# A change to a kernel

A Trainium2 kernel in raw Bass. Each change is traced through the code before it is run; then its result is given, and at the end why.

## The inputs

From the reference program:

~~~python
D_MODEL = 1024
BATCH = 1
SEQ = 512
DEPTH = 2
HEAD_DIM = 64
RET_HEADS = 4
RET_DK = 64
RET_DV = 128
DIL_HEADS = 4
SB_HEADS = 4
MIX_WIDTH = RET_HEADS * RET_DV + DIL_HEADS * HEAD_DIM + SB_HEADS * HEAD_DIM
IN_SIZES = (RET_HEADS * RET_DK, RET_HEADS * RET_DK, RET_HEADS * RET_DV, RET_HEADS * RET_DV,
            DIL_HEADS * HEAD_DIM, DIL_HEADS * HEAD_DIM, DIL_HEADS * HEAD_DIM,
            SB_HEADS * HEAD_DIM, SB_HEADS * HEAD_DIM, SB_HEADS * HEAD_DIM)
IN_WIDTH = sum(IN_SIZES)
D_FF = 2816
BLOCK = 128
RET_CHUNK = 128
WINDOWS = (128, 512, 2048)
DILATIONS = (1, 4, 16)
ROPE_THETA = 10000.0
ALPHA = (2.0 * DEPTH) ** 0.25
BETA = (8.0 * DEPTH) ** -0.25
LN_EPS = 1e-5
GN_EPS = 1e-6
FFN_RES = 0.5
N_MOD = 9
ROT_DIM = HEAD_DIM // 4
ROPE_THETA_2 = 500000.0
A_HEADS = (D_MODEL // 2) // (2 * HEAD_DIM)
B_HEADS = (D_MODEL // 2) // HEAD_DIM
KV_LORA = D_MODEL // 4
IDX_HEADS = 4
IDX_DIM = 64
TOPK_MAX = 256
QBLOCK = 128
C_WIDTH = D_MODEL // 2
CONV_W = 3
def setup_inputs(seed=0):
    out = dict(first_inputs(seed))
    for name, value in second_inputs(seed + 1).items():
        if name != "x":
            out[name + "_2"] = value
    return out
def setup_inputs(seed=0):
    import zlib
    import numpy as np
    out = dict(_drawn_inputs(seed))
    spreads = {}
    factors = {'g_xattn_2': 8.0,
     'g_mem_2': 5.845,
     'gq_x_2': 8.0,
     'gk_x_2': 8.0,
     'lam_q1_2': 6.734,
     'lam_q2_2': 6.533,
     'g_kv_b_2': 5.274,
     'gq_b_2': 8.0,
     'gk_b_2': 8.0,
     'g_kidx_2': 3.614,
     'pool_scale_2': 3.533}
    for name, (base, spread) in spreads.items():
        noise = np.random.default_rng([zlib.crc32(name.encode()), seed]).standard_normal(out[name].shape)
        drawn = base * np.exp(spread * noise) if base else spread * noise
        out[name] = __import__('jax').numpy.asarray(drawn.astype(out[name].dtype))
    for name, factor in factors.items():
        out[name] = (out[name] * factor).astype(out[name].dtype)
    return out
~~~

## The kernel

This version passes the check below. Parts that the changes do not touch are left out, as marked.

~~~python
from contextlib import ExitStack
import numpy as np
import concourse.bass as bass
from concourse import mybir
F32 = mybir.dt.float32
F32R = mybir.dt.float32r
I32 = mybir.dt.int32
ALU = mybir.AluOpType
ACT = mybir.ActivationFunctionType
AXX = mybir.AxisListType.X
P = 128
S = 512
# ... lines 13 to 42 left out
        self.i, self.after = i, after
class Ring:
    def __init__(self, ids):
        self.ids, self.after, self.busy, self.n = list(ids), {}, set(), 0
    def spare(self):
        return len(self.ids) - len(self.busy)
    def take(self, among=None):
        for _ in self.ids:
            i = self.ids[self.n % len(self.ids)]
            self.n += 1
            if i not in self.busy and (among is None or i in among):
                self.busy.add(i)
                return Use(i, self.after.get(i))
        assert False, "no buffer is free"
    def free(self, use, *events):
        self.busy.discard(use.i)
        self.after[use.i] = list(events)
# ... lines 60 to 64 left out
        self.sid, self.s, self.free, self.acc = sid, s, free, None
class Plan:
    def __init__(self, stream):
        self.steps = []
        self.stream, self.order = stream, []
        self.banks, self.held = Ring(range(6)), Ring((6, 7))
# ... lines 71 to 76 left out
        self.bg, self.active, self.depth, self.reserve = [], [], 6, 0
        self.pace, self.rest, self.burst = 1, 0, 1
# ... lines 79 to 82 left out
    def add(self, step, *args):
        self.steps.append((step, args))
# ... lines 85 to 106 left out
    def take(self, name, idx, raw=False, ada=True, late=False):
        j = self.taken
        self.taken += 1
        self.order.append((name, idx, raw, late))
        if raw:
            return Chunk(j, None)
        if self.stream:
            assert self.stream[j] == (name, idx, raw, late)
            done = 0
            for i in range(j, min(len(self.stream), j + NS)):
                if self.stream[i][2]:
                    continue
                done += i > j
                if done > NW - 1:
                    break
                if i >= self.nsplit:
                    self.add("low", *self.split(i))
                    self.nsplit = i + 1
        self.due += self.rate if ada else 0
        if self.due >= 1:
            self.due -= 1
            self.ada()
        return Chunk(j, self.place.get(j, 0))
# ... lines 130 to 275 left out
    def toks(self, ch, kt, nc, tiles, x, ver, c0=0, n=None):
# ... lines 277 to 279 left out
        for i in tiles:
            self.add("mmt", self.pid, ch, kt, nc, i, tiles, c0, n, b, x, ver)
# ... lines 282 to 312 left out
    def late(self, norm, names, wide=(P, P), total=None):
        sid, s, out = norm.sid, norm.s, []
        su, uv, var = self.small.take(), self.held.take(), self.held.take()
# ... lines 316 to 341 left out
        for n, after in ((1, ("ln.fold", sid, 8)), (5, ("ln.fold", sid, 9)), (6, ("ln.fold", sid, 7))):
# ... lines 343 to 356 left out
        self.held.free(var, ("rs.v", sid))
# ... lines 358 to 373 left out
        self.held.free(uv, ("uv.out", sid, 1))
# ... lines 375 to 382 left out
    def root(self, total, done):
        rid = self.new()
        yield
        st, y = self.held.take(), self.yr.take()
# ... lines 387 to 389 left out
        self.held.free(st, ("rs.v", rid))
# ... lines 391 to 421 left out
    def rms_norm(self, name, l, total, meanwhile=None):
        rid, low = self.new(), None
        st, y = self.held.take(), self.yr.take()
# ... lines 425 to 427 left out
        self.held.free(st, ("rs.v", rid))
# ... lines 429 to 443 left out
        total, after, rb = (self.new(), []), None, []
# ... lines 445 to 528 left out
        after = self.norm(*nxt) if nxt else None
# ... lines 530 to 549 left out
    def tick(self):
        while self.bg and callable(self.bg[0]) and self.bg[0]():
            self.bg.pop(0)
        self.rest = max(self.rest - 1, 0)
        for _ in range(self.burst):
            if (not self.bg or callable(self.bg[0]) or len(self.active) >= self.depth or self.rest
                    or self.tmp.spare() < self.reserve):
                break
            self.active.append(self.bg.pop(0))
        else:
            self.rest = self.pace
        self.active = [u for u in self.active if next(u, "end") != "end"]
    def until(self, ready):
        while not ready():
            self.tick()
    def pipeline(self, units=()):
        self.bg.extend(units)
        while self.bg or self.active:
            self.tick()
    def first_mixer(self, l, norm):
        extra = [("xm", i) for i in range(3)]
        gates = [("xg", i) for i in range(4)]
        sb_done, dil_done, out_done, ropes, rooted, parted = [], [], {}, [], [], []
        def proj(idx, key):
            ch = self.take("w_in", l * 12 + idx, ada=False)
            for t in range(2):
                b, pid = self.feat(ch, 8, 256, t, "h", hv, turn=False)
                self.add("m_copy", l, key, t, pid, b)
                self.banks.free(b, ("m.p", l, key, t))
                self.tick()
            self.release(ch, ("proj", pid))
        def tproj(idx, key, c0):
            ch = self.take("w_in", l * 12 + idx, ada=False)
            for i in (0, 2):
                b, pid = self.toks(ch, 8, 256, [i, i + 1], "h", hv)
                self.add("m_tcopy", l, key, i, c0, pid, b)
                self.banks.free(b, ("m.v", l, key, c0, i))
                if key == "rv":
                    self.active.append(centred(i, c0))
            self.release(ch, ("proj", pid))
            return ("proj", pid)
        def centred(i, c0):
            yield
            self.add("m_center", l, i, c0)
        def roped(key, kind):
            for t in range(2):
                yield
                b, q = self.banks.take(), self.tmp.take()
                self.add("m_rope", l, key, t, kind, b, q)
                self.banks.free(b, ("m.sin", l, key, t))
                self.tmp.free(q, ("m.r", l, key, t))
            ropes.append(key)
        def sb_unit(pr, j, cell):
            z, q = [], []
            for c in range(2):
                z.append(self.banks.take())
                q.append(self.tmp.take())
            self.add("sb_z", l, pr, j, z, q)
            yield
            for c in range(2):
                self.banks.free(z[c], ("sb.a", l, pr, j, c))
            self.add("sb_keep", l, pr, j, z, q)
            yield
            yield
            b = []
            for c in range(2):
                b.append(self.banks.take())
                self.banks.free(b[c], ("sb.d", l, pr, j, c))
            self.add("sb_sum", l, pr, j, b, q)
            yield
            if not cell:
                cell.append(self.held.take())
            self.add("sb_mask", l, pr, j, q)
            yield
            self.add("sb_av", l, pr, j, cell[0], q)
            for c in range(2):
                self.tmp.free(q[c], ("sb.o", l, pr, j, c))
            if j == 0:
                self.held.free(cell[0], ("sb.kept", l, pr))
                sb_done.append(pr)
        def sb_units():
            for pr in range(2):
                cell = []
                for j in (3, 2, 1, 0):
                    yield sb_unit(pr, j, cell)
        def ret_unit(pr, j, cells):
            b, q = [], []
            for c in range(2):
                b.append(self.banks.take())
                q.append(self.tmp.take())
                self.banks.free(b[c], ("ret.d", l, 2 * pr + c, j))
            self.add("ret_s", l, pr, j, b, q)
# ... lines 642 to 652 stand in the diff
            st2 = self.held.take()
            prev = None
            for h in range(5):
                if h < 4:
                    q = self.tmp.take()
                    self.add("ret_sq", l, h, q)
                if prev is not None:
                    self.add("ret_var", l, h - 1, st2, prev)
                    self.tmp.free(prev, ("ret.var", l, h - 1))
                prev = q
                if h % 2:
                    yield
            y = self.yr.take()
            self.add("ret_rs", l, st2, y)
            self.held.free(st2, ("rs.v", "ret%d" % l))
            rooted.append(y)
            yield
            yield
            for h in range(4):
                b = self.banks.take()
                self.add("ret_out", l, h, y, b)
                self.banks.free(b, ("ret.out", l, h))
                self.add("m_part", l, h, h % 2, self.hv, self.hfree)
                parted.append(h)
                if h % 2:
                    yield
            self.yr.free(y, ("ret.sp2", l, 3))
        def ret_units():
            for pr in range(2):
                cells = []
                for j in range(4):
                    yield ret_unit(pr, j, cells)
            yield ret_norm()
        def pacing(pace, burst, depth):
            self.pace, self.burst, self.depth = pace, burst, depth
            return True
        def dil_units():
            for pr in range(2):
                cell = []
                for i in range(4):
                    for c in range(2):
                        yield self.attend("dil", l, 2 * pr + c, i, (i + 1) * P, cell, i == 3 and c == 1, None, dil_done)
        one, two, free = self.late(norm, (("w_in", l * 12 + 9), ("w_in", l * 12 + 10)))
        for key, tiles in (("sq", one), ("sk", two)):
            for t, (q, pid, su, col) in enumerate(tiles):
                self.add("m_late", l, key, t, pid, q, su, col)
                self.tmp.free(q, ("m.p", l, key, t))
        self.small.free(su, ("m.p", l, "sk", 1))
        hv = self.hv
        for i in extra + gates:
            self.tmp.after[i] = [free]
# ... lines 704 to 722 stand in the diff
            ch = self.take("w_in", l * 12 + 4 + c, ada=False)
            for t in range(2):
                b, pid = self.feat(ch, 8, 256, t, "h", hv, turn=False)
                self.until(lambda: ("xg", 2 * c + t) not in self.tmp.busy)
                self.add("m_gate", l, 2 * c + t, pid, b, self.tmp.after[("xg", 2 * c + t)])
                self.banks.free(b, ("m.g", l, 2 * c + t))
                self.tick()
            self.release(ch, ("proj", pid))
        self.hfree = ("proj", pid)
        self.hv += 1
        self.until(lambda: len(dil_done) == 2)
        order = (6, 7, 4, 5, 0, 1, 2, 3)
        for i, n in enumerate(order[:4]):
            self.add("m_part", l, n, i % 2, self.hv, self.hfree)
        self.until(lambda: rooted)
        self.tmp.ids = [i for i in self.tmp.ids if i not in extra]
        gate = self.gate(l, 5, 1.0)
        norm = self.project_out("w_out", l * 4, 8, 256, "h", self.hv, gate, "ln", order,
                                (l, 1, (l, 6, 7), None), ready=lambda n: n in parted or n >= 4)
        self.pace, self.burst, self.depth = 1, 1, 6
        self.small.free(gate[0], ("x", NT - 1, self.xv[NT - 1]))
        return norm
    def attend(self, kind, l, h, i, n, cell, last, free=None, done=None):
        u = (kind, l, h, i)
        b, q, sm = self.banks.take(), self.tmp.take(), self.small.take()
        self.add("at_score", u, n, b, q, sm)
        self.banks.free(b, ("at.x", u) if kind == "x" else ("at.m", u))
        if kind == "b":
            yield
        self.add("at_exp", u, n, b, q, sm)
        yield
        self.add("at_norm", u, n, q, sm)
        self.small.free(sm, ("at.n", u))
        yield
        b, p = self.banks.take(), self.tmp.take()
        self.add("at_turn", u, n, b, q, p)
        self.tmp.free(q, ("at.t", u))
        self.banks.free(b, ("at.p", u))
        yield
        yield
        if not cell:
            cell.append(self.held.take())
        self.add("at_av", u, n, p, cell[0], last, self.hv, free or self.hfree)
        self.tmp.free(p, ("at.o", u))
        if last:
            o = cell[0]
            if kind == "x":
                self.held.free(o, ("o.lo", l, h), ("o.hi", l, h))
            elif kind == "dil":
                self.held.free(o, ("dil.kept", l, h // 2))
                done.append(h // 2)
            else:
                self.held.free(o, ("h.lo", self.hv, 4 + h // 2), ("h.hi", self.hv, 4 + h // 2))
    def rope_tables(self):
        self.add("pos_load", self.hv)
        for _ in range(24):
            yield
        self.add("pos_cast")
        yield
        b = self.banks.take()
        self.add("pos_mm", b)
        yield
        self.add("pos_angle", b)
        self.banks.free(b, ("pos.ang",))
        for r in range(2):
            for i in range(4):
                self.add("pos_turn", r, i)
                yield
            self.add("pos_sin", r)
            yield
        s, b = self.small.take(), self.banks.take()
        self.add("lam", s, b)
        self.banks.free(b, ("lam.e",))
        self.small.free(s, ("lam",))
    def even_mixer(self, norm):
        extra = [("xe", 0), ("xe", 1)] + [("xc", k) for k in range(5)]
        pend = []
        st = {"n": 0, "ev": [], "free": None}
        done, spare = {}, []
        def flush():
# ... lines 803 to 829 left out
        def root(total):
# ... lines 831 to 833 left out
            rid, y, b, sq = self.new(), self.yr.take(), self.held.take(), self.squares(*total)
# ... lines 835 to 838 left out
            self.held.free(b, ("ew",))
# ... lines 840 to 879 left out
        one, two, free = self.late(norm, (("w_kiwi", 0), ("w_in_e", 7)), (P, 4), total)
# ... lines 881 to 884 left out
        self.reserve, self.depth = 3, 7
# ... lines 886 to 912 left out
        self.bg.append(lambda: "ew" in done)
        self.bg.append(group(0, 2, [("ki", 0)]))
        self.bg.append(lambda: ("ki", 0) in done)
        def index():
            for i in (1, 2, 3):
# ... lines 918 to 924 left out
                if i == 3:
                    for k in range(3):
                        self.tmp.after["xq", k] = [("ix.r", 3, c) for c in range(4)]
                        spare.append(("xq", k))
                    self.tmp.ids += spare
# ... lines 930 to 937 left out
        self.bg.append(index())
# ... lines 939 to 943 left out
        for c in range(2):
            ch = self.take("w_in_e", 8 + c)
            for i in (0, 2):
# ... lines 947 to 952 left out
                self.bg.append(group(1, 16, [(key, n) for key in ("qa", "ka") for n in range(4)],
# ... lines 954 to 956 left out
        def a_unit(h, i, cell):
# ... lines 958 to 978 left out
            if not cell:
                cell.append(self.held.take())
            self.add("ea_av", h, i, p, cell[0])
            self.tmp.free(p, ("ea.o", h, i))
            if i == 3:
                self.held.free(cell[0], ("ea.kept", h))
                o_done.append(h)
        def a_units():
            for h in range(4):
                cell = []
                yield lambda h=h: ("ka", h) in done
                for i in range(4):
                    yield a_unit(h, i, cell)
        self.bg.extend(a_units())
        proj(6, "ckv", 0, 0)
        sq, pend[:] = list(pend), []
        held = []
        def compressed():
# ... lines 997 to 1010 left out
            held.extend(qs)
# ... lines 1012 to 1014 left out
        self.until(lambda: held)
        self.hv += 1
        for k, q in enumerate(held):
# ... lines 1018 to 1036 left out
        self.active.append(group(2, 16, [(key, n) for key in ("qb", "kb") for n in range(4)]))
# ... lines 1038 to 1042 left out
        def scores():
            for k in range(4):
                self.tmp.after["xa", k] = [("ea.m", 3, 3, 1)]
                spare.append(("xa", k))
            self.tmp.ids += spare[3:]
            self.depth = 10
# ... lines 1049 to 1067 left out
        def b_units():
            for pr in range(4):
                cell = []
                for i in range(4):
                    if (pr, i) == (0, 3):
                        yield lambda: ("bm", 3) in done
                    for c in range(2):
                        yield self.attend("b", 0, 2 * pr + c, i, (i + 1) * P, cell, i == 3 and c == 1)
        self.bg.append(lambda: len(o_done) == 4 and len(spare) == 3 and scores())
        self.bg.append(a_norm())
        self.bg.append(lambda: ("kb", 3) in done and ("bm", 2) in done)
# ... lines 1079 to 1083 left out
        self.tmp.ids = [i for i in self.tmp.ids if i not in extra + spare]
        self.reserve, self.depth = 0, 6
    def odd_mixer(self, total):
# ... lines 1087 to 1113 left out
        for step, i in enumerate((6, 7, 2, 3, 4, 5, 0, 1)):
# ... lines 1115 to 1122 left out
            if i == 7:
# ... lines 1124 to 1127 left out
                self.bg.append(pool())
            if i in (4, 5):
                self.bg.extend([conv(2 * i - 8), conv(2 * i - 7)])
# ... lines 1131 to 1136 left out
    def cross(self, l, name):
# ... lines 1138 to 1187 left out
        def tiles_of(ch, x, ver, X, n0, n, eager=False):
# ... lines 1189 to 1208 left out
        def qproj(c):
            sq, self.hfree = tiles_of(self.take("wq_x", l * 2 + c), "h", self.hv, "qx", 2 * c, S, c == 0)
            self.bg.append(head_norm("qx", [2 * c, 2 * c + 1], sq))
        later, mfree = [], []
        self.bg.append(memory())
# ... lines 1214 to 1221 left out
        self.bg.extend(later)
        qproj(0)
        vproj(1)
        def units(heads):
            for h in heads:
                cell = []
                for i in range(4):
                    yield self.attend("x", l, h, i, 256, cell, i == 3, mfree)
        self.bg.append(lambda: done.get("qx", 0) >= 2 and done.get("kx", 0) == 4)
        self.bg.extend(units((0, 1)))
        qproj(1)
        self.bg.append(lambda: done.get("qx", 0) == 4)
        self.burst, self.depth = 2, 10
        self.pipeline(units((2, 3)))
        self.burst, self.depth = 1, 6
# ... lines 1237 to 1239 left out
    def whole(self):
# ... lines 1241 to 1244 left out
        for l in range(2):
# ... lines 1246 to 1248 left out
            if l == 1:
                self.add("c2_load", self.hv)
                self.bg.append(self.rope_tables())
# ... lines 1252 to 1270 left out
    def take(self, *a, **k):
        return self
# ... lines 1273 to 1279 left out
    def wait_ge(self, *events):
        for event in events:
            if event is None or not self.live:
                continue
            if isinstance(event, list):
                self.wait_ge(*event)
                continue
            sem, n = self.book.at[event]
            if self.seen.get(sem, 0) < n:
                self.seen[sem] = n
                self.i.wait_ge(self.book.sems[sem], n)
# ... lines 1291 to 1299 left out
def tensor(e, m, plan):
# ... lines 1301 to 1362 left out
    def mmt(pid, ch, kt, nc, i, tiles, c0, n, b, x, ver):
# ... lines 1364 to 1369 left out
        for k in range(kt):
            e.wait_ge((x[0] + ".lo", ver, k))
            xh, xl = m.parted(x, k)
            ins = mul3(out, xh[:, i * P:(i + 1) * P], xl[:, i * P:(i + 1) * P], wh[:, k, c0:c0 + n],
                       wl[:, k, c0:c0 + n], k == 0, k == kt - 1)
# ... lines 1375 to 1444 left out
    def ret_s(l, pr, j, b, q):
        for c in range(2):
            r, n = slice(64 * c, 64 * c + 64), S - j * P
            e.wait_ge(("m.r", l, "rq", 1), ("m.r", l, "rk", 1), b[0].after, b[1].after)
            mul(m.bank(b[c])[:, 0:n], m.t["rk"][r, pr, j * P:(j + 1) * P], m.t["rq"][r, pr, j * P:S]).then_inc(
                *e.up("pe_score", "ret.s", l, 2 * pr + c, j))
    def ret_av(l, h, j, o, q):
        e.wait_ge(("ret.d", l, h, j), o.after, ("m.c", l, 256 * (h // 2), 2))
        mul(m.bank(o)[:, j * P:S], m.t["rv"][:, j, h * P:(h + 1) * P], m.tmp(q)[:, 0:S - j * P], j == 0, j == 3).then_inc(
            *e.up("pe_av", "ret.o", l, h, j))
    def ret_var(l, h, st, q):
        e.wait_ge(("ret.sq", l, h), st.after)
        stat(m.bank(st), h, 4, m.tmp(q), m.col128, True, True).then_inc(*e.up("pe_norm", "ret.var", l, h))
    def ret_out(l, h, y, b):
        e.wait_ge(("rs", "ret%d" % l), b.after)
        spread(m.bank(b), m.y(y), [4 * i + h for i in range(4)]).then_inc(*e.up("pe_norm", "ret.sp2", l, h))
# ... lines 1461 to 1478 left out
    def e_stat(sn, pend, b, free):
        e.wait_ge(b.after)
        c0, w = pend[0][3], 2 * len(pend)
        for q, key, t, col in pend:
            e.wait_ge(("e.sq", key, t))
            ins = stat(m.bank(b), col - c0, w, m.tmp(q), m.blk, True, True, n=2)
# ... lines 1485 to 1552 left out
    run(plan, dict(
        mm=mm, mm2=mm2, mmt=mmt, ada_row=ada_row, ada_turn=ada_turn, ada_col=ada_col, ada_sum=ada_sum, ln_mean=ln_mean, ln_var=ln_var,
        ln_spread=ln_spread, rms_a=rms_a, rms_b=rms_b, root=root, m_rope=m_rope, sb_z=sb_z, sb_sum=sb_sum,
        sb_av=sb_av, ret_s=ret_s, ret_av=ret_av,
# ... lines 1557 to 1564 left out
def scalar(e, m, plan):
# ... lines 1566 to 1647 left out
    def m_tcopy(l, key, i, c0, pid, b):
        e.wait_ge(("proj", pid))
        copy(m.t[key][:, i:i + 2, c0:c0 + 256], m.bank(b).rearrange("p (a n) -> p a n", a=2)).then_inc(
            *e.up("act_evict", "m.v", l, key, c0, i))
# ... lines 1652 to 1673 left out
    def sb_av(l, pr, j, o, q):
        if j == 0:
            e.wait_ge(("sb.o", l, pr, 0, 0), ("sb.o", l, pr, 0, 1))
            copy(m.t["sq"][:, pr, :], m.bank(o)).then_inc(*e.up("act_evict", "sb.kept", l, pr))
    def ret_av(l, h, j, o, q):
        if j == 3:
            e.wait_ge(("ret.o", l, h, 3), ("sb.o", l, 1, 0, 1))
            copy(m.ret(h), m.bank(o)).then_inc(*e.up("act_evict", "ret.kept", l, h))
    def ret_sq(l, h, q):
        e.wait_ge(("ret.kept", l, h), q.after)
        act.activation(m.tmp(q), m.ret(h), ACT.Square).then_inc(*e.up("act_sq", "ret.sq", l, h))
    def m_part(l, n, odd, hv, hfree):
        e.wait_ge(("sb.kept", l, n - 6) if n >= 6 else ("dil.kept", l, n - 4) if n >= 4 else ("ret.out", l, n), hfree)
# ... lines 1687 to 1696 left out
    def at_av(u, n, p, o, last, hv, hfree):
# ... lines 1698 to 1700 left out
        elif last and u[0] == "dil":
            e.wait_ge(("at.o", u))
            copy(m.t["dq"][:, u[2] // 2, :], m.bank(o)).then_inc(*e.up("act_evict", "dil.kept", u[1], u[2] // 2))
# ... lines 1704 to 1744 left out
    def ea_av(h, i, p, o):
        if i == 3:
            e.wait_ge(("ea.o", h, 3))
            copy(m.t["qa"][:, h, :], m.bank(o)).then_inc(*e.up("act_evict", "ea.kept", h))
# ... lines 1749 to 1754 left out
    def an_sq(h, q):
        e.wait_ge(("ea.kept", h), q.after)
# ... lines 1757 to 1788 left out
    run(plan, dict(
        begin=begin, split=split, ada_row=ada_row, mod_h=mod_h, act=act_, a_part=a_part, xsq=xsq, xg=xg, ln_sub=ln_sub,
        late_copy=late_copy, ln_h=ln_h, act_late=act_late, hg=hg, root=root, ln_x=ln_x, rms_b=rms_b, m_copy=m_copy, m_tcopy=m_tcopy, m_gate=m_gate, sb_z=sb_z, sb_sum=sb_sum, sb_av=sb_av,
        ret_av=ret_av, ret_sq=ret_sq, m_part=m_part, at_exp=at_exp, at_turn=at_turn, at_av=at_av, pos_sin=pos_sin,
# ... lines 1793 to 1795 left out
def vector(e, m, plan):
# ... lines 1797 to 1931 left out
                *e.up("dve_uv", "uv.u", sid, c))
            ins = dve.tensor_copy(m.small(su)[0:rows, 4 + c:5 + c], m.bank(b)[0:rows, at + 1:at + 2])
            ins.then_inc(*(e.up("dve_uv", "uv.out", sid, i) if t else e.up("dve_uv", "uv.v", sid, i)))
        e.wait_ge(("uv.out", sid, i))
    def late(pid, q, mean, rs, su, col, rows):
        x = m.tmp(q)[0:rows, :]
        e.wait_ge(("late.p", pid))
        dve.scalar_tensor_tensor(x, m.bank(mean)[0:rows, :], m.small(su)[0:rows, col:col + 1], x, ALU.mult, ALU.add).then_inc(
            *e.up("dve_late", "late.m", pid))
        e.wait_ge(("late.m", pid))
        dve.tensor_tensor(x, x, m.bank(rs)[0:rows, :], ALU.mult).then_inc(*e.up("dve_late", "late", pid))
    def ln_h(sid, rs, s, hfree, hv, qs, n0, n1):
        A, B = m.small(s)[:, 0:8], m.small(s)[:, 8:16]
        e.wait_ge(("ln.rs", sid), ("ln.c", sid, 5), hfree)
        for n in range(n0, n1):
            e.wait_ge(("ln.sq", sid, n))
            dve.tensor_tensor(m.XR[:, n, :], m.XR[:, n, :], m.bank(rs), ALU.mult).then_inc(*e.up("dve_ln", "ln.sc", sid, n))
            if n % 2:
                e.wait_ge(("h.q", hv, n - 1))
                h_low(hv, n - 1, m.tmp(qs[n - 1]))
            else:
                e.wait_ge(("ln.sc", sid, n))
                dve.tensor_scalar(m.HH[:, n, :], m.XR[:, n, :], A[:, n:n + 1], B[:, n:n + 1], ALU.mult, ALU.add).then_inc(
                    *e.up("dve_hh", "h.hi", hv, n))
    def rms_a(rid, total, st, y):
        rsqrt(rid, m.bank(st)[:, 0:4], 4, 1e-6, y, ("rms.st", rid))
    def rms_b(rid, name, l, y, b, qs, xv, hfree, hv, low_of):
        if low_of:
            low(*low_of, [0])
            low(*low_of, [1])
        e.wait_ge(("rms.rs", rid))
        for n in range(NT):
            e.wait_ge(xe(n, xv[n]), qs[n].after)
            dve.scalar_tensor_tensor(m.tmp(qs[n]), m.XR[:, n, :], m.vec(name, l * 8 + n), m.bank(b), ALU.mult,
                                     ALU.mult).then_inc(*e.up("dve_ln", "rms.q", rid, n))
            if n % 2:
                h_low(hv, n - 1, m.tmp(qs[n - 1]))
            if n in (2, 4) and low_of:
                low(*low_of, [n // 2 + 1])
    def hg(name, l, n, v, free, hv):
        e.wait_ge(("h.hi", hv, n))
        dve.scalar_tensor_tensor(m.HL[:, n, :], m.XR[:, n, :], m.vec(name, l * 8 + n), m.HH[:, n, :].bitcast(F32),
                                 ALU.mult, ALU.subtract).then_inc(*e.up("dve_h", "h.lo", hv, n))
    def relu2(pid, b, q, rb):
        x = m.tmp(q)
        e.wait_ge(("proj", pid), q.after, rb)
        dve.tensor_tensor(x, m.bank(b), m.RB, ALU.mult).then_inc(*e.up("dve_act", "act", pid))
        e.wait_ge(("act", pid))
        dve.scalar_tensor_tensor(x, x, 0.0, x, ALU.max, ALU.mult).then_inc(*e.up("dve_ffn", "act.sq", pid))
    def glu_late(pid, q, pid2, r, su, col):
        e.wait_ge(("act", pid), ("late", pid2))
        dve.scalar_tensor_tensor(m.tmp(q), m.tmp(r), m.small(su)[:, 4 + col:5 + col], m.tmp(q), ALU.add, ALU.mult).then_inc(
            *e.up("dve_ffn", "glu", pid2))
    def m_late(l, key, t, pid, q, su, col):
        e.wait_ge(("late", pid))
        dve.tensor_scalar(m.t[key][:, t, :], m.tmp(q), m.small(su)[:, 4 + col:5 + col], 0.125 if key == "sq" else 1.0,
                          ALU.add, ALU.mult).then_inc(*e.up("dve_evict", "m.p", l, key, t))
    def glu(pid, gid, b, q):
        e.wait_ge(("proj", pid), ("act", gid))
        dve.tensor_tensor(m.tmp(q), m.tmp(q), m.bank(b), ALU.mult).then_inc(*e.up("dve_ffn", "glu", pid))
    def m_rope(l, key, t, kind, b, q):
        x = m.t[key][:, t, :]
        e.wait_ge(("c1",), ("m.turn", l, key, t), q.after)
        dve.tensor_tensor(m.tmp(q), m.bank(b), m.c1(kind + "_sin"), ALU.mult).then_inc(*e.up("dve_rope", "m.sin", l, key, t))
        e.wait_ge(("m.sin", l, key, t), ("m.cos", l, key, t))
        dve.tensor_tensor(x, x, m.tmp(q), ALU.add).then_inc(*e.up("dve_rope", "m.r", l, key, t))
    def sb_keep(l, pr, j, z, q):
        n = S - j * P
        for c in range(2):
            a, nk, zz = m.tmp(q[c])[:, 0:n], m.nk(c, j), m.bank(z[c])[:, 0:n]
            e.wait_ge(("sb.ln", l, pr, j, c), ("sb.sum", l, pr - 1, 0, c) if pr else None)
            dve.scalar_tensor_tensor(nk, zz, 0.0, a, ALU.max, ALU.add).then_inc(*e.up("dve_sb", "sb.nk", l, pr, j, c))
            e.wait_ge(("sb.nk", l, pr, j, c))
            dve.tensor_tensor(a, zz, nk, ALU.subtract).then_inc(*e.up("dve_sb", "sb.a", l, pr, j, c))
    def sb_sum(l, pr, j, b, q):
        for c in range(2):
            a = m.tmp(q[c])[:, 0:S - j * P]
            e.wait_ge(("sb.sum", l, pr, j, c), ("sb.a", l, pr, j, c))
            dve.tensor_tensor(a, a, m.bank(b[c])[:, 0:S - j * P], ALU.subtract).then_inc(
                *e.up("dve_sb", "sb.d", l, pr, j, c))
# ... lines 2012 to 2018 stand in the diff
                                 -1.0 / P, v, ALU.mult, ALU.add).then_inc(*e.up("dve_ret", "m.c", l, c0, i))
    def ret_s(l, pr, j, b, q):
        n = S - j * P
        for c in range(2):
            h = 2 * pr + c
            e.wait_ge(("c1",), ("ret.s", l, h, j), q[c].after)
            dve.tensor_tensor(m.tmp(q[c])[:, 0:n], m.bank(b[c])[:, 0:n], m.c1("decay%d" % h)[:, 0:n], ALU.mult).then_inc(
                *e.up("dve_ret", "ret.d", l, h, j))
    def ret_rs(l, st, y):
        rsqrt("ret%d" % l, m.bank(st)[:, 0:16], 16, 1e-6, y, ("ret.var", l, 3))
    def ret_out(l, h, y, b):
        g = m.t["rg"][:, h, :]
        e.wait_ge(("ret.sp2", l, h), ("ret.g", l, h))
        dve.tensor_tensor(g, g, m.bank(b), ALU.mult).then_inc(*e.up("dve_ret", "ret.out", l, h))
    def m_part(l, n, odd, hv, hfree):
        if odd:
            h_low(hv, n, m.mixed(n))
    def at_score(u, n, b, q, sm):
        mx, nm = m.small(sm)[:, 0:1], m.small(sm)[:, 1:2]
        e.wait_ge(("at.s", u), sm.after)
        if u[0] == "x":
            dve.tensor_reduce(mx, m.bank(b)[:, 0:n], AXX, ALU.max).then_inc(*e.up("dve_at", "at.m", u))
            e.wait_ge(("at.m", u))
            dve.tensor_scalar(nm, mx, -1.0, None, ALU.mult).then_inc(*e.up("dve_at", "at.nm", u))
        else:
            i = u[3]
            if u[0] == "dil":
                e.wait_ge(("c1",))
                bias = m.c1("dil_mask")[:, 384 - i * P:S]
            elif i == 0:
                bias = m.causal[:, 384:S]
            else:
                e.wait_ge(("bm", i))
                bias = m.bm(i)
            e.wait_ge(q.after)
            dve.tensor_tensor_reduce(m.tmp(q)[:, 0:n], m.bank(b)[:, 0:n], bias, -1.0, 3e38, ALU.add, ALU.min, nm).then_inc(
                *e.up("dve_at", "at.m", u))
    def at_norm(u, n, q, sm):
        a, total, rc = m.tmp(q)[:, 0:n], m.small(sm)[:, 2:3], m.small(sm)[:, 3:4]
        e.wait_ge(("at.x", u))
        dve.reciprocal(rc, total).then_inc(*e.up("dve_at", "at.rc", u))
        e.wait_ge(("at.rc", u))
        dve.tensor_scalar(a, a, rc, None, ALU.mult).then_inc(*e.up("dve_at", "at.n", u))
    def at_av(u, n, p, o, last, hv, hfree):
        if last and u[0] == "x":
            e.wait_ge(("o.hi", u[1], u[2]))
            dve.tensor_tensor(m.OL[:, u[2], :], m.bank(o), m.OH[:, u[2], :].bitcast(F32), ALU.subtract).then_inc(
                *e.up("dve_h", "o.lo", u[1], u[2]))
        elif last and u[0] == "b":
            h_low(hv, 4 + u[2] // 2, m.bank(o))
    def pos_cast():
        e.wait_ge(("pos",))
        dve.tensor_copy(m.NUM[0:1, :], m.POSI).then_inc(*e.up("dve_pos", "pos.cast"))
    def pos_angle(b):
        e.wait_ge(("pos.mm",))
        dve.tensor_scalar(m.ANG, m.bank(b), m.inv, None, ALU.mult).then_inc(*e.up("dve_pos", "pos.ang"))
    def pos_turn(r, i):
        n, t, shift = m.NUM, m.TURN[r], 0.25 * r
        if i:
            e.wait_ge(("pos.t", r, 2 * i - 1))
        else:
            e.wait_ge(("pos.t", 0, 7) if r else ("pos.ang",))
        if i == 0:
            ins = dve.tensor_scalar(n, m.ANG, 1.0 / TWO_PI, shift, ALU.mult, ALU.add)
        elif i == 1:
            ins = dve.tensor_scalar(n, n, -MAGIC, None, ALU.add)
        elif i == 2:
            ins = dve.scalar_tensor_tensor(t, n, -C2, t, ALU.mult, ALU.add)
        else:
            ins = dve.tensor_scalar(t, t, shift * TWO_PI, PI_LOW, ALU.add, ALU.min)
        ins.then_inc(*e.up("dve_pos", "pos.t", r, 2 * i))
        e.wait_ge(("pos.t", r, 2 * i))
        if i == 0:
            ins = dve.tensor_scalar(n, n, MAGIC, None, ALU.add)
        elif i == 1:
            ins = dve.scalar_tensor_tensor(t, n, -C1, m.ANG, ALU.mult, ALU.add)
        elif i == 2:
            ins = dve.scalar_tensor_tensor(t, n, -C3, t, ALU.mult, ALU.add)
        else:
            ins = dve.tensor_scalar(t, t, -PI_LOW, None, ALU.max)
# ... lines 2099 to 2109 left out
    def e_stat(sn, pend, b, free):
        c0, w = pend[0][3], 2 * len(pend)
        e.wait_ge(("e.st", sn), free)
        dve.tensor_copy(m.t["st"][:, :, c0:c0 + w], m.bank(b)[:, 0:4 * w].rearrange("p (a n) -> p a n", a=4)).then_inc(
# ... lines 2114 to 2132 left out
    def g_rs(gid, n, y, ready, ew):
        own, c0 = 8 if gid == 2 else n, 0 if gid else 16
        v = m.NV[:, 0:4 * n].rearrange("p (a n) -> p a n", a=4)
        src, w = spans((c0, c0 + own), m.small(ew)[:, 0:4])
# ... lines 2137 to 2298 left out
def gpsimd(e, m, plan):
# ... lines 2300 to 2321 left out
        for n, a, b, after in ((1, 1, 0, ("ln.sq", sid, 1)), (3, 3, 2, ("ln.sq", sid, 3)), (8, 3, 1, ("ln.fold", sid, 3))):
# ... lines 2323 to 2355 left out
    def ret_out(l, h, y, b):
        g = m.t["rg"][:, h, :]
        e.wait_ge(("m.g", l, h), ("ret.kept", l, h))
        pool.tensor_tensor(g, m.ret(h), g, ALU.mult).then_inc(*e.up("pool_ret", "ret.g", l, h))
# ... lines 2360 to 2420 left out
class Mem:
# ... lines 2422 to 2500 left out
    def spare(self, key, n, at):
        t, _ = self.put(key, [P, n, S], at)
        for i in range(n):
            self.extra[key, i] = t[:, i, :]
# ... lines 2505 to 2514 left out
    def first_mixer(self):
        at = self.parts(("sq", [2, S]), ("sk", [2, S]), ("sv", [4, 256]), ("rq", [2, S]), ("rk", [2, S]), ("nk", [2, 1280]),
                        ("rv", [4, S]), ("rg", [4, S]), ("dq", [2, S]), ("dk", [2, S]), ("dv", [4, 256]))
        self.spare("xm", 3, at)
        for k in range(4):
            self.extra["xg", k] = self.t["rg"][:, k, :]
    def even_mixer(self):
        at = self.parts(("qi", [2, S]), ("ki", [S]), ("bm", [1152]), ("wi", [4, 4]), ("st", [4, 18]),
                        ("qa", [4, S]), ("ka", [4, S]), ("va", [4, S]), ("qb", [4, S]), ("kb", [4, S]), ("vb", [4, S]))
        self.spare("xe", 2, at)
# ... lines 2525 to 2531 left out
    def odd_mixer(self):
# ... lines 2533 to 2540 left out
        self.spare("xo", 2, at)
    def cross(self):
# ... lines 2543 to 2546 left out
        self.spare("xx", 6, at)
# ... lines 2548 to 2588 left out
    def ret(self, h):
# ... lines 2590 to 2638 left out
def consts():
# ... lines 2640 to 2671 left out
    for name, freq in (("ret", 1.0 / (10000.0 ** np.linspace(0.0, 1.0, 32))),
# ... lines 2673 to 2774 left out
~~~

## The check

Each version is built for the chip and then run in the instruction-level simulator with its race detector on. The run must end, and the outputs must be finite and agree with the reference within bounds. A version can fail by a data race, a semaphore race, a deadlock, NaN or inf, wrong values, a read of memory that it has not written, or a refusal by the build. The simulator fills memory that was never written with NaN and refuses most reads of bytes that still belong to an earlier tile.

## Change 1, to the kernel above

~~~diff
--- before.py
+++ after.py
@@ -642,11 +642,13 @@
             yield
             for c in range(2):
                 if j == 0:
-                    cells.append(self.held.take())
-                self.add("ret_av", l, 2 * pr + c, j, cells[c], q[c])
+                    ring = self.held if self.held.spare() else self.banks
+                    cells.append((ring, ring.take()))
+                ring, cell = cells[c]
+                self.add("ret_av", l, 2 * pr + c, j, cell, q[c])
                 self.tmp.free(q[c], ("ret.o", l, 2 * pr + c, j))
                 if j == 3:
-                    self.held.free(cells[c], ("ret.kept", l, 2 * pr + c))
+                    ring.free(cell, ("ret.kept", l, 2 * pr + c))
                     out_done[2 * pr + c] = True
         def ret_norm():
             yield
@@ -704,19 +706,19 @@
         self.tmp.ids += extra + gates
         tproj(11, "sv", 0)
         self.bg.extend(sb_units())
-        self.pace = 2
+        self.depth = 5
         proj(6, "dq")
         proj(7, "dk")
         self.active += [roped("dq", "dil"), roped("dk", "dil")]
         tproj(8, "dv", 0)
-        self.bg.append(lambda: len(ropes) >= 2 and pacing(1, 2, 8))
+        self.bg.append(lambda: len(ropes) >= 2 and pacing(1, 2, 9))
         self.bg.extend(dil_units())
         proj(0, "rq")
         proj(1, "rk")
         self.active += [roped("rq", "ret"), roped("rk", "ret")]
         tproj(2, "rv", 0)
         tproj(3, "rv", 256)
-        self.bg.append(lambda: len(ropes) == 4 and len(sb_done) == 2 and len(dil_done) == 2 and pacing(1, 1, 6))
+        self.bg.append(lambda: len(ropes) == 4 and len(sb_done) == 2 and len(dil_done) >= 1 and pacing(1, 1, 9))
         self.bg.extend(ret_units())
         self.tmp.ids = [i for i in self.tmp.ids if i not in gates]
         for c in range(2):
@@ -2012,7 +2014,7 @@
     def m_center(l, i, c0):
         v = m.t["rv"][:, i:i + 2, c0:c0 + 256].rearrange("p a (g n) -> p a g n", n=P)
         total = m.RM[:, 0:4].rearrange("p (a g) -> p a g", a=2)
-        e.wait_ge(("m.v", l, "rv", c0, i))
+        e.wait_ge(("m.v", l, "rv", c0, i), ("m.c", l, c0, 0) if i else ("m.c", l, 0, 2) if c0 else None)
         dve.tensor_reduce(total, v, AXX, ALU.add).then_inc(*e.up("dve_ret", "m.total", l, c0, i))
         e.wait_ge(("m.total", l, c0, i))
         dve.scalar_tensor_tensor(v, m.RM[:, 0:4].rearrange("p (a g o) -> p a g o", a=2, o=1).to_broadcast([P, 2, 2, P]),
~~~

### Trace

1. Hunks, in order.
 - `ret_unit`: at `j == 0` each of two heads takes an accumulator bank from `held` (ids 6, 7) or, with no spare there, from `banks` (ids 0 to 5). The pair `(ring, use)` goes into `cells`, and the free at `j == 3` goes to that ring.
 - `self.pace = 2` goes and `self.depth = 5` comes, for the phase with the sb units.
 - The dilated phase runs at depth 9 instead of 8.
 - The gate before the retention units asks for `len(dil_done) >= 1` instead of 2, with depth 9 instead of 6.
 - Vector `m_center`: a wait on the previous `m.c` before `RM[:, 0:4]` is overwritten.

2. Ring bookkeeping. For pr = 0, j = 0, c = 0 appends `cells[0]` and c = 1 appends `cells[1]`; `ring, cell = cells[c]` reads the one just made. For j = 1, 2, 3 the same pairs are read, since the four generators share `cells`. Each unit resumes after its first yield in starting order, so j = 0 fills the list first. `ring` is rebound per c before `ring.free(cell, ...)`, so the bank returns to its own ring. This closes.

3. Could the retention units take both held banks before the second dilated pair gets its own, so that `self.held.take()` meets the assert? Let dilated unit 9 (pr = 1, i = 0, c = 0) start at tick A. `attend` for "dil" adds score and exp at A, norm at A+1, turn at A+2, nothing at A+3, and takes the held bank at A+4. Units 9 to 16 need at least four ticks at burst 2, so unit 16 starts at A+3 at the earliest. The lambda therefore passes at A+4 at the earliest, and the first retention unit starts then. Its accumulator take comes after its first yield, at A+5. By then unit 9 has its bank. A tighter depth only delays unit 16. This closes.

4. On this earliest schedule, at A+5 the second dilated pair holds one of 6 and 7. Head 0 takes the other, and head 1 finds `held.spare()` 0 and takes from `banks`. Later, pr = 1, j = 0 starts four ticks after pr = 0, j = 0, and takes at +5. The pr = 0, j = 3 unit starts at +3 and frees at +4. Thus at most two retention accumulators live at once.
 `ret_norm` starts after pr = 1, j = 3 and yields before its held take, so that unit has already freed. The last dilated unit, started before the gate, is also past its five-tick life. The held take there has a bank.

5. Is a long-lived accumulator among banks 0 to 5 overwritten? `take` skips any id in `busy`, and the accumulator stays busy until j = 3. At most two of six are occupied, normally one; each other visible user holds one or two. The first write, `mul(m.bank(o)[:, j * P:S], ..., j == 0, j == 3)`, is preceded by `e.wait_ge(..., o.after, ...)`, the bank's last readers. At j = 0 the output is columns 0:512, the whole 2 KiB bank. The Trainium skill's PSUM page says a first matmul clears the written bits of that bank, and later ones add where the bit is set. For j = 1, 2, 3 the columns start at 128, 256, 384, all set at j = 0. No other group opens in that bank meanwhile.
 The next user waits for `ret.kept`, the Scalar copy, so two engines do not meet in the bank.

6. The gate now lets retention start while dilated pair 1 is running. Does `m.ret(h)` cover `dq`, `dk` or `dv`? The body of `ret` is left out. The copy waits for `("ret.o", l, h, 3), ("sb.o", l, 1, 0, 1)`, the last sb reads. That fits memory of the sb tensors: `sk` (2 x 512) and `sv` (4 x 256) lie side by side and make 2048 columns, exactly four heads of 512. A home in the dilated tensors would have called for a dilated event. The printed lines show no overlap, but this is not proved.

7. sb phase. `sb_keep` for pr = 1 waits for `("sb.sum", l, pr - 1, 0, c)` before rewriting `nk`. With pace 2 the step `sb_sum(pr0, j0)` at T+3 was added before `sb_keep(pr1, j3)`, also at T+3. Pace falls to its earlier value, presumably 1. If pr1 j3 starts at T+1, its keep is added at T+2, ahead of the sum. Vector would then wait for a PE step placed later, and should the sum's banks be the z banks of pr1 j3, PE would wait for `sb.a` of that keep: a cycle.

8. Test with the printed ticks. `proj(6)` and `proj(7)` tick twice each: j3, j2, j1, j0 start at ticks 0, 1, 2, 3. Then two `roped` generators join, making 6 active at tick 4. Since 6 >= 5 nothing starts. A sb unit ends at its start + 5, so j3 leaves at tick 5; 5 remain at tick 6, and still nothing starts. At tick 6 the two `roped` end and `sb_sum(pr0, j0)` is added. The unit pr1 j3 starts at 7 and its keep is at 8, after the sum. So the new depth gives the spacing back. If `feat` ticks in its left-out lines, the spacing changes and the cycle of step 7 becomes possible. That stays a residual risk.

9. Temporary tiles at depth 9. A dilated unit holds one tile throughout: q until `at_turn`, then p; both only during the exchange. Nine units need about ten. The pool has its base ids plus `xm` (3), plus `xg` (4) until the gates leave. The base count is left out; `rms_b` names `qs[n]` for all n in `range(NT)`, which suggests a base of several. Retention units take two tiles and free them a tick later, before the unit started then takes its own: two at one start per tick. No shortage can be shown.
 The gate loop still waits until `("xg", k)` is not busy before `m_gate` and passes its `after` events.

10. `m_center`. Order added: (c0 0, i 0), (0, 2), (256, 0), (256, 2). The conditional parses as: i = 2 waits for `m.c` of the same c0, i = 0; i = 0 with c0 = 256 waits for `m.c(l, 0, 2)`; the first waits for nothing new. Each event is an increment earlier on the same Vector queue, so no cycle. This wait orders the read of `RM` by the previous instruction before the reduce that overwrites it. The names match `"m.c", l, c0, i`.

11. The gate now lets retention and dilated work interleave. `pe_score`, `pe_av` and `act_evict` are each raised by one engine in its program order, and waits look up counts in `book.at`, so a new interleaving changes the counts consistently. `ret_s` waits for `m.r` of rq and rk, `ret_av` for `m.c(l, 256 * (h // 2), 2)`; by step 10 that event now also follows the earlier centrings. `self.until(lambda: len(dil_done) == 2)` still stands before the first `m_part` steps. The loosened gate drops no data wait.

12. Weighing. The riskiest new access is the retention accumulator in an ordinary bank, closed by `o.after` before and `ret.kept` after. The held take is safe by the tick count in step 3. What remains open is the place of `m.ret(h)`, the tile count and the sb spacing if hidden ticks exist; of these a deadlock would be the likeliest failure. The printed lines lead to no fault, so the forecast is a pass.

Verdict before the run: it passes the check (chance of passing: 71 in 100).

### Result

The version passed the check. It also gave the right result on a Trainium2 chip.

## Why change 1 passed

A near version failed with a data race:

~~~text
RaceCondition: Single-core race (core 0)
WRITE(s_rm_59) without proper synchronization with prior op READ(s_rm_59) which is DVE instruction #605, but this WRITE is only synchronized with DVE instructions through #604.
[cut]
~~~

From that version to this one:

~~~diff
--- before.py
+++ after.py
@@ -2015,5 +2015,5 @@
         v = m.t["rv"][:, i:i + 2, c0:c0 + 256].rearrange("p a (g n) -> p a g n", n=P)
         total = m.RM[:, 0:4].rearrange("p (a g) -> p a g", a=2)
-        e.wait_ge(("m.v", l, "rv", c0, i))
+        e.wait_ge(("m.v", l, "rv", c0, i), ("m.c", l, c0, 0) if i else ("m.c", l, 0, 2) if c0 else None)
         dve.tensor_reduce(total, v, AXX, ALU.add).then_inc(*e.up("dve_ret", "m.total", l, c0, i))
         e.wait_ge(("m.total", l, c0, i))
~~~

The place most easily broken is the scratch `m.RM[:, 0:4]`, shared by every `m_center`. The `scalar_tensor_tensor` that raises `m.c` reads it, and the next call's `tensor_reduce` overwrites it. The call order is (c0 0, i 0), (0, 2), (256, 0), (256, 2). In each layer, `("m.c", l, c0, 0) if i else ("m.c", l, 0, 2) if c0 else None` makes each call after the first wait for its predecessor's `m.c`.

Without that addition the near version raced: a write of `s_rm_59` was synchronized only through DVE #604, while the read is #605. Likely #604 is one call's `tensor_reduce`, covered by the `m.total` wait, #605 its `scalar_tensor_tensor`, and the write the next call's `tensor_reduce`.

The rule comes from the message: a write that reuses a scratch buffer must be ordered after its last reader, even on the same engine. The vector page says its DRAIN does not make a same-engine read-after-write safe.

The kernel before the change lacks the wait too. Likely other Vector steps between the calls waited for events past the reader, and the new pace, depth and gate removed that chance cover; no printed run isolates this.

An accumulator taken from `banks` holds through its `busy` mark, `o.after` and `ret.kept`.

The trace in hindsight. The forecast was right. Step 10 decided it: it listed the four calls in order, parsed the conditional and tied the wait to the overwritten `RM`. It did not ask what had ordered these accesses before the change, and step 12 ranked the retention accumulator as the riskiest access, while the near version failed at `RM`. The result settles for this build the doubts of steps 6, 7, 8 and 9: no overlap through `m.ret(h)` was reported, no cycle from the sb spacing, no shortage of temporary tiles. Steps 6 and 9 rested on left-out lines, and step 8 on `feat` not ticking in its left-out lines.

To carry over. When a change reorders background work, check each scratch buffer reused by successive calls, such as `m.RM`, for an explicit wait from the last reader to the next writer, even when both are on the Vector queue.
